# A change to a kernel

A Trainium2 kernel in raw Bass for eight cores. Each change is traced through the code before it is run; then its result is given, and at the end why.

## The inputs

From the reference program:

~~~python
D_MODEL = 2048
BATCH = 4
SEQ = 2048
DEPTH = 1
D_MIX = D_MODEL
ATTN_WIDTH = D_MIX // 2
GMLP_WIDTH = D_MIX - ATTN_WIDTH
ATTN_HEAD_DIM = 128
N_ATTN_HEADS = ATTN_WIDTH // ATTN_HEAD_DIM
DIFF_HALF = ATTN_HEAD_DIM // 2
ROPE_DIM = DIFF_HALF // 4
ROPE_THETA = 500000.0
N_GMLP_HEADS = 8
GMLP_HEAD_DIM = GMLP_WIDTH // N_GMLP_HEADS
CHUNK = 128
Q_BLOCK = 128
QK_WIDTH = N_ATTN_HEADS * 2 * DIFF_HALF
IN_WIDTH = 2 * QK_WIDTH + ATTN_WIDTH + 2 * GMLP_WIDTH
D_FF = 5632
CONV_WIDTH = 3
PLE_DIM = 256
EPS = 1e-6
kernel_name = "hybrid_diffattn_gmlp_convffn_encoder"
def setup_inputs(seed: int = 0) -> dict:
    key = jax.random.key(seed)
    ks = jax.random.split(key, 24)
    f32 = jnp.float32
    nrm = lambda k, shape, s: jax.random.normal(k, shape, f32) * s
    gain = lambda k, shape: 1.0 + 0.05 * jax.random.normal(k, shape, f32)
    L = DEPTH
    x = jax.random.normal(ks[0], (BATCH, SEQ, D_MODEL), f32)
    p = jax.random.normal(ks[1], (DEPTH, BATCH, SEQ, PLE_DIM), f32)
    positions = jnp.broadcast_to(jnp.arange(SEQ, dtype=jnp.int32), (BATCH, SEQ))
    return {
        "x": x,
        "p": p,
        "positions": positions,
        "g_mix": gain(ks[2], (L, D_MODEL)),
        "w_in": nrm(ks[3], (L, D_MODEL, IN_WIDTH), D_MODEL ** -0.5),
        "lambda_q1": nrm(ks[4], (L, DIFF_HALF), 0.1),
        "lambda_k1": nrm(ks[5], (L, DIFF_HALF), 0.1),
        "lambda_q2": nrm(ks[6], (L, DIFF_HALF), 0.1),
        "lambda_k2": nrm(ks[7], (L, DIFF_HALF), 0.1),
        "g_subln": gain(ks[8], (L, ATTN_HEAD_DIM)),
        "gmlp_ln_g": gain(ks[9], (L, GMLP_WIDTH)),
        "gmlp_ln_b": nrm(ks[10], (L, GMLP_WIDTH), 0.02),
        "w_spatial": nrm(ks[11], (L, N_GMLP_HEADS, CHUNK, CHUNK), CHUNK ** -0.5),
        "b_spatial": gain(ks[12], (L, N_GMLP_HEADS, CHUNK)),
        "w_out": nrm(ks[13], (L, D_MIX, D_MODEL), D_MIX ** -0.5),
        "g_ffn": gain(ks[14], (L, D_MODEL)),
        "w_up": nrm(ks[15], (L, D_MODEL, 2 * D_FF), D_MODEL ** -0.5),
        "conv_w": nrm(ks[16], (L, CONV_WIDTH, 2 * D_FF), CONV_WIDTH ** -0.5),
        "conv_b": nrm(ks[17], (L, 2 * D_FF), 0.02),
        "w_down": nrm(ks[18], (L, D_FF, D_MODEL), D_FF ** -0.5),
        "g_ple": gain(ks[19], (L, D_MODEL)),
        "w_ple_gate": nrm(ks[20], (L, D_MODEL, D_MODEL), D_MODEL ** -0.5),
        "w_ple_up": nrm(ks[21], (L, PLE_DIM, D_MODEL), PLE_DIM ** -0.5),
        "g_final": gain(ks[22], (D_MODEL,)),
    }
~~~

## The kernel

This version passes the check below. Parts that the changes do not touch are left out, as marked.

~~~python
import itertools
import math
import types
from contextlib import ExitStack
import numpy as np
import concourse.bass as bass
import concourse.mybir as mybir
from concourse.bass_utils import run_bass_kernel_spmd
F32 = mybir.dt.float32
BF16 = mybir.dt.bfloat16
I32 = mybir.dt.int32
AF = mybir.ActivationFunctionType
# ... lines 13 to 15 left out
S = 2048
NOWN = 1024
DFF = 5632
EPS = 1e-6
# ... lines 20 to 31 left out
class Reg:
    __slots__ = ("w", "r", "name")
    def __init__(self, name=""):
        self.w = None
        self.r = {}
        self.name = name
class DSem:
    def __init__(self, sem):
        self.sem = sem
        self.cnt = 0
class Eng:
    def __init__(self, name):
        self.name = name
        self.items = []
        self.sem = None
        self.cnt = 0
# ... lines 48 to 50 left out
class Plan:
    def __init__(self, sems):
        self.pool = list(sems)
# ... lines 54 to 57 left out
    def new_dsem(self):
        d = DSem(self.newsem())
        self.dsems.append(d)
        return d
    def _waits(self, e, reads, writes):
        deps = {}
        def add(tok):
            if tok is None:
                return
            sem, val = tok
            k = id(sem)
            if k in deps:
                if deps[k][1] < val:
                    deps[k] = (sem, val)
            else:
                deps[k] = (sem, val)
# ... lines 74 to 80 left out
        for k, (sem, val) in deps.items():
# ... lines 82 to 86 left out
            waits.append((sem, val))
# ... lines 88 to 97 left out
    def op(self, en, fn, reads=(), writes=(), inc=True):
        e = self.E[en]
        if e.sem is None or (e.cnt >= EPOCH and not e.pending):
            e.sem = self.newsem()
            e.owned.add(id(e.sem))
            e.cnt = 0
        waits = self._waits(e, reads, writes)
        tok = (e.sem, e.cnt + 1)
        e.items.append((waits, _freeze(fn), ("inc", e.sem) if inc else None))
        if inc:
            e.cnt += 1
            e.pending = False
        else:
            e.pending = True
        self._mark(tok, reads, writes)
    def dma(self, en, fn, dsem, reads=(), writes=(), after=()):
        e = self.E[en]
        waits = self._waits(e, reads, list(writes) + list(after))
        dsem.cnt += 16
        tok = (dsem.sem, dsem.cnt)
        e.items.append((waits, _freeze(fn), ("dma", dsem.sem)))
        self._mark(tok, reads, writes)
    def inherit(self, new, olds):
        for o in olds:
            for tok in ([o.w] if o.w else []) + list(o.r.values()):
                k = id(tok[0])
                if k not in new.r or new.r[k][1] < tok[1]:
                    new.r[k] = tok
    def barrier(self, engines=("pe", "act", "dve", "pool", "sp")):
        toks = []
        for n, e in self.E.items():
            assert not e.pending
            if e.sem is not None and e.cnt > 0:
                toks.append((e.sem, e.cnt))
        for d in self.dsems:
            if d.cnt > 0:
                toks.append((d.sem, d.cnt))
        for n in engines:
            e = self.E[n]
            waits = []
            for sem, val in toks:
                k = id(sem)
# ... lines 140 to 144 left out
                waits.append((sem, val))
            if waits:
                e.items.append((waits, None, None))
    def replay(self, en, eng):
        for waits, fn, post in self.E[en].items:
            for sem, val in waits:
                eng.wait_ge(sem, val)
# ... lines 152 to 157 left out
NB = 342
BLK = ((0, 342), (342, 342), (684, 342))
NT = 1026
def build_nc():
    nc = bass.Bass("TRN2", target_bir_lowering=False, dynamic_dma_scratch_size=4096)
    def din(name, shape, dt=F32):
        return nc.dram_tensor(name, list(shape), dt, kind="ExternalInput").ap()
    xo_d = din("xo", [2, 8, 128, 1024])
    xa_d = din("xa", [2, 8, 128, 1024])
    xh_d = din("xh", [2, 128, 1024])
# ... lines 168 to 182 left out
    wo_d = din("wo", [16, 128, 2048])
# ... lines 184 to 187 left out
    y_d = nc.dram_tensor("y", [16, 128, NOWN], F32, kind="ExternalOutput").ap()
    TOTAL = 225000 // 4
    with ExitStack() as es:
        big = es.enter_context(nc.sbuf_tensor("big", [128, TOTAL], F32))
        ps = es.enter_context(nc.psum_tensor("ps", [128, 8, 512], F32))
        sems = [es.enter_context(nc.semaphore("s%d" % i)) for i in range(100)]
        P = Plan(sems)
        off = [0]
        def carve(nbytes):
            o = off[0]
            off[0] += (nbytes + 31) // 32 * 32
            assert off[0] <= TOTAL * 4, off[0]
            return o
        def V(o, dt, *dims):
            n = 1
            for d_ in dims:
                n *= d_
            assert o % 4 == 0
            if dt == F32 or dt == I32:
                ap = big[:, o // 4:o // 4 + n]
                if dt == I32:
                    ap = ap.bitcast(I32)
            else:
                ap = big[:, o // 4:o // 4 + (n + 1) // 2].bitcast(BF16)
                if n % 2:
                    ap = ap[:, 0:n]
            if len(dims) == 2:
                ap = ap.rearrange("p (a b) -> p a b", a=dims[0])
            elif len(dims) == 3:
                ap = ap.rearrange("p (a b c) -> p a b c", a=dims[0], b=dims[1])
            return ap
        Z1 = carve(36864)
        Z2 = carve(32768)
        Z3 = carve(32768)
        Z5 = carve(32768)
        Z4 = carve(16640)
        Z6 = carve(16640)
        NW = 6
        ZW = carve(NW * 4096)
        ZT = carve(2 * 4128)
        ZR = carve(4128)
        ZRO = carve(4128)
# ... lines 230 to 235 stand in the diff
        lams = V(carve(32), F32, 8)
        neglam = lams[:, 4:5]
        wsTb = V(carve(2048), BF16, 8, 128)
        cw = V(carve(1408), F32, 88, 4)
        rtok = V(carve(96), F32, 24)
        stat = V(carve(512), F32, 128)
        ZQ = carve(1376)
        invf = V(carve(32), F32, 8)[:, 0:1]
        xga = V(Z1, BF16, 16, 1152)
        xgb = V(Z2, BF16, 16, 1024)
        kT = V(Z3, BF16, 8, 2048)
# ... lines 247 to 254 left out
        TC = V(ZT, F32, 1032)
        TS = V(ZT + 4128, F32, 1032)
        rown = V(ZR, F32, 1032)
        roth = V(ZRO, F32, 1024)
        KS = [V(ZS + i * 2080, BF16, 1040) for i in range(3)]
        KB = [V(ZS + i * 1040, BF16, 512) for i in range(6)]
        RT = [V(Z6 + 8256 + i * 2048, F32, 512) for i in range(4)]
        TO = [V(Z4 + i * 4096, F32, 1024) for i in range(2)]
        posi = V(Z4 + 8192, I32, NT)
        ang = V(Z4 + 12304, F32, NT)
        angk = V(Z6, F32, NT)
        angi = V(Z6 + 4128, I32, NT)
        gel = V(Z2, BF16, 9, 1024)
        biash = V(Z2 + 18432, F32, 8, 128)
        ut = [V(Z2 + 22528 + i * 4128, F32, 1032) for i in range(2)]
# ... lines 270 to 284 stand in the diff
        hg = V(Z5 - 64, BF16, 16, NT)
        ACT_O = [Z3 + i * 2048 for i in range(15)] + [Z4 + i * 2048 for i in range(16)]
        hf = [V(ZT + i * 4128, F32, 1032) for i in range(2)]
        ta = [V(ZR, F32, 1024), V(ZS, F32, 1024)]
        sgb = [V(ZS + 4096, BF16, 1024), V(ZE, BF16, 1024)]
        rffn = V(ZRO, F32, 1032)
        Rb = [Reg("bank%d" % i) for i in range(8)]
        R_c = Reg("const")
# ... lines 293 to 299 left out
        def pe(out, lhsT, rhs, start, stop, reads, writes, inc):
            P.op("pe", lambda e: e.matmul(out, lhsT=lhsT, rhs=rhs, start=start, stop=stop), reads=reads, writes=writes, inc=inc)
        def act(out, in_, func, reads, writes, **kw):
            P.op("act", lambda e: e.activation(out=out, in_=in_, func=func, **kw), reads=reads, writes=writes)
        def tt(out, a, b, op, reads, writes, en="dve"):
            P.op(en, lambda e: e.tensor_tensor(out=out, in0=a, in1=b, op=op), reads=reads, writes=writes)
        def stt(out, a, sc, b, op0, op1, reads, writes):
            P.op("dve", lambda e: e.scalar_tensor_tensor(out=out, in0=a, scalar=sc, in1=b, op0=op0, op1=op1), reads=reads, writes=writes)
        def tsc(out, a, s1, s2, op0, op1, reads, writes, en="dve"):
            if s2 is None:
                P.op(en, lambda e: e.tensor_scalar(out=out, in0=a, scalar1=s1, scalar2=None, op0=op0), reads=reads, writes=writes)
            else:
                P.op(en, lambda e: e.tensor_scalar(out=out, in0=a, scalar1=s1, scalar2=s2, op0=op0, op1=op1), reads=reads, writes=writes)
        def cpy(out, a, reads, writes, en="dve"):
            P.op(en, lambda e: e.tensor_copy(out=out, in_=a), reads=reads, writes=writes)
        WU = []
        def four(w, a, b):
            return [w[a, u] for u in range(4)] if b is None else [w[t] for t in range(a, b)]
# ... lines 318 to 325 stand in the diff
            gr.append((a0_, n_))
            a0_ += n_
        ffn_order = []
        for gi, (p0, npr) in enumerate(gr):
            ffn_order += [("up", gi, p) for p in range(p0 + (1 if gi else 0), p0 + npr)]
            if gi + 1 < len(gr):
                ffn_order.append(("up", gi + 1, gr[gi + 1][0]))
            ffn_order.append(("down", gi, 0))
        for kind, gi, p in ffn_order:
            if kind == "up":
                WU += [wup_d[p], wup_d[44 + p]]
            else:
# ... lines 338 to 343 stand in the diff
                self.once = once
                self.reg = Reg("w")
                self.ds = P.new_dsem()
        wfree = [Slot(ZW + i * 4096) for i in range(NW)]
        wlive = []
        wnext = [0]
        wuse = [0]
        def pump(limit=1000, reads=()):
            while wfree and wnext[0] < min(limit, len(WU)):
                sl = wfree.pop(0)
                src = WU[wnext[0]]
                wnext[0] += 1
                dst = V(sl.o, BF16, 2048) if len(src.shape) == 2 else V(sl.o, BF16, src.shape[1], 128)
                P.dma("pool", lambda e: e.dma_start(out=dst, in_=src), sl.ds, reads=reads, writes=[sl.reg])
                wlive.append(sl)
        def take(n=1):
            got = wlive[wuse[0]:wuse[0] + n]
            assert len(got) == n
            wuse[0] += n
# ... lines 363 to 373 stand in the diff
            P.dma(en, lambda e: e.dma_start(out=dst, in_=src), P.new_dsem(), writes=[cr[nm]], after=after)
        cload("gcols", gcols, gcols_d)
        DS_x = [P.new_dsem() for _ in range(4)]
        x_i = [0]
        sq_i = [0]
        R_XS = [Reg() for _ in range(4)]
        R_SQ = [Reg() for _ in range(2)]
        R_ACC = [Reg(), Reg()]
        R_xgb = [[Reg() for _ in range(16)] for _ in range(2)]
        R_xga = [[Reg() for _ in range(16)] for _ in range(3)]
        x_q = []
        def x_issue(src):
# ... lines 386 to 388 left out
            P.dma("sp", lambda e: e.dma_start(out=XS[s], in_=src), DS_x[s], writes=[R_XS[s]])
            x_q.append(s)
        def load_piece(c0, dst, R_dst, a, i):
# ... lines 392 to 395 left out
            tsc(dst[:, k1, c0:c0 + 512], xs[:, 1, :], gcols[:, 0, k1:k1 + 1], None, ALU.mult, None, [R_XS[s], cr["gcols"]],
# ... lines 397 to 399 left out
            else:
# ... lines 401 to 403 left out
                tt(ACC[a], ACC[a], SQ[q], ALU.add, [R_SQ[q]], [R_ACC[a]])
            if i == 7:
                tt(ACC[a][:, 0:512], ACC[a][:, 0:512], ACC[a][:, 512:1024], ALU.add, [], [R_ACC[a]])
        def load_halo(a, i):
# ... lines 408 to 415 left out
            P.op("dve", lambda e: e.tensor_reduce(out=dst, in_=SQ[q].rearrange("p (k n) -> p n k", k=8), axis=AX.X, op=ALU.add),
                 reads=[R_SQ[q]], writes=[R_ACC[a]])
            if i == 1:
                tt(ACC[a][:, 0:128], ACC[a][:, 0:128], ACC[a][:, 128:256], ALU.add, [], [R_ACC[a]])
                for k in range(1, 16):
                    R_xga[2][k] = R_xga[2][0]
        def lnexp(dst, R_dst):
            act(dst, dst, AF.Ln, [], [R_dst])
            act(dst, dst, AF.Exp, [], [R_dst], scale=-0.5)
        def rstd_bcast(acc, R_acc, n, dst, R_dst, b, scale=1.0 / D):
            pe(ps[:, b, 0:n], onesf, acc, True, True, [R_acc, R_c], [Rb[b]], True)
            tsc(dst, ps[:, b, 0:n], scale, EPS, ALU.mult, ALU.add, [Rb[b]], [R_dst])
            lnexp(dst, R_dst)
        def rstd_tok(acc, R_acc, ntile, t0, R_dst, b):
            for t in range(ntile):
                pe(ps[:, b, t:t + 1], acc[:, t * 128:(t + 1) * 128], onesf[:, 0:1], True, True, [R_acc, R_c], [Rb[b]], t == ntile - 1)
            dst = rtok[:, t0:t0 + ntile]
            tsc(dst, ps[:, b, 0:ntile], 1.0 / D, EPS, ALU.mult, ALU.add, [Rb[b]], [R_dst])
# ... lines 434 to 436 left out
        def lambdas():
            for i in range(2):
                tt(lamt[:, i, :], lamv[:, 2 * i, :], lamv[:, 2 * i + 1, :], ALU.mult, [cr["lamv"]], [R_lam])
                P.op("dve", lambda e: e.tensor_reduce(out=lams[:, i:i + 1], in_=lamt[:, i, :], axis=AX.X, op=ALU.add), writes=[R_lam])
            act(lams[:, 2:4], lams[:, 0:2], AF.Exp, [], [R_lam])
            tt(lams[:, 4:5], lams[:, 3:4], lams[:, 2:3], ALU.subtract, [], [R_lam])
            tsc(lams[:, 4:5], lams[:, 4:5], -0.2, None, ALU.add, None, [], [R_lam])
            tsc(gsubc, gsubc, 0.8, None, ALU.mult, None, [cr["gsub"]], [R_lam])
        def table_steps(which, n, tabs, rstd, R_r, R_t):
# ... lines 446 to 448 left out
            P.inherit(cr["pos"], R_XS + [R_ang])
            P.dma("sp", lambda e: e.dma_start(out=pi, in_=pos_d[which]), P.new_dsem(), writes=[cr["pos"]])
            yield
            cpy(a, pi, [cr["pos"]], [R_ang])
            tsc(a, a, invf, None, ALU.mult, None, [cr["invf"]], [R_ang])
# ... lines 454 to 476 left out
        R_KS = [Reg() for _ in range(3)]
        DS_k = [P.new_dsem() for _ in range(3)]
# ... lines 479 to 482 left out
        def move(st, R_st, ds, pieces, n, dstT, R_list, col, after):
            rg = Reg()
            for d0, hh, s0, m in pieces:
                P.dma("sp", lambda e: e.dma_start(out=dstT[d0:d0 + m, hh, col:col + n], in_=st[s0:s0 + m, 0:n]), ds,
                      reads=[R_st], after=after)
                R_list[hh].append(rg)
            rg.w = (ds.sem, ds.cnt)
# ... lines 490 to 529 left out
        R_tca = [Reg()]
        R_kT = [[[] for _ in range(8)] for _ in range(2)]
# ... lines 532 to 534 left out
        DS_kb = [P.new_dsem() for _ in range(6)]
# ... lines 536 to 548 left out
        def k_mm(t, blk, b):
# ... lines 550 to 552 left out
            wt = V(kslots[t].o, BF16, 16, 128)
# ... lines 554 to 651 left out
        for _ in steps:
# ... lines 653 to 665 left out
        P.dma("sp", lambda e: e.dma_start(out=biash, in_=bsb_d), P.new_dsem(), writes=[R_bias])
        for r in R_KS:
            P.inherit(r, R_KB)
        TB = [(0, 1, 2), (3, 4, 5)]
# ... lines 670 to 693 left out
        TB = [(0, 1, 2), (3, 4, 5)]
        def b3(ap, m=NB):
            return ap[:, 0:3 * m].rearrange("p (a b) -> p a b", a=3)
        def gu_tile(t):
            (sl,) = take()
            wt = V(sl.o, BF16, 16, 128)
            bs = TB[t % 2]
# ... lines 701 to 708 left out
        def spatial_bias():
            for i in range(2):
                pe(ps[:, 4 + i, :], onesb, wsTb[:, 4 * i:4 * i + 4, :].rearrange("p a b -> p (a b)"), True, True, [R_c, cr["wsT"]],
                   [Rb[4 + i]], True)
                for k in range(4):
                    hh = 4 * i + k
                    stt(biash[:, hh, :], ps[:, 4 + i, k * 128:(k + 1) * 128], lncols[:, 1, hh:hh + 1], biash[:, hh, :], ALU.mult, ALU.add,
# ... lines 716 to 722 left out
        tsc(mr, bnmv[:, :, 1], EPS, None, ALU.add, None, [], [R_bn])
        lnexp(mr, R_bn)
        R_RQ = [R_ut[0], R_ut[1], Reg(), Reg()]
        vn_work = list(range(9))
        def vn_hook():
            for t in vn_work[:2]:
                P.op("dve", lambda e: e.tensor_scalar(out=gel[:, t, :], in0=gel[:, t, :], scalar1=bnmv[:, t, 0:1], scalar2=mr[:, t:t + 1],
                                                      op0=ALU.subtract, op1=ALU.mult), reads=[R_bn], writes=[R_gel[t]])
            del vn_work[:2]
        RQ = [ut[0], ut[1], V(ZRO + 640, F32, 342), V(ZRO + 640 + 1376, F32, 342)]
        for r in (R_RQ[2], R_RQ[3]):
            P.inherit(r, R_roth)
        R_qb = [[Reg() for _ in range(3)] for _ in range(8)]
        sp_i = [0]
        def spatial_mm():
# ... lines 738 to 745 left out
            stt(sx.rearrange("p (a b) -> p a b", a=4), ps[:, b, :].rearrange("p (a b) -> p a b", a=4), lncols[:, 0, hh:hh + 1],
                biash[:, hh, :].unsqueeze(1).broadcast_to([128, 4, 128]), ALU.mult, ALU.add, [Rb[b], R_bias, cr["lncols"]], [R_sx])
# ... lines 748 to 752 left out
        def q_mm(t):
            (sl0[t],) = take()
            wt = V(sl0[t].o, BF16, 16, 128)
            bs = TB[t % 2]
            for bi, (x0, m) in enumerate(BLK):
                for kc in range(16):
                    pe(ps[:, bs[bi], 0:m], wt[:, kc, :], xga[:, kc, x0:x0 + m], kc == 0, kc == 15, [sl0[t].reg] + xra(x0, m, kc),
                       [Rb[bs[bi]]], kc == 15)
# ... lines 761 to 764 left out
        pa, ra = ps[:, 0:3, 0:NB], [Rb[0], Rb[1], Rb[2]]
        pb, rb = ps[:, 3:6, 0:NB], [Rb[3], Rb[4], Rb[5]]
        tt(b3(ut[0]), pa, b3(TC), ALU.mult, ra + R_tca, [R_ut[0]])
        tt(b3(ut[1]), pa, b3(TS), ALU.mult, ra + R_tca, [R_ut[1]])
        for bi, (x0, m) in enumerate(BLK):
            for which, (tab, base, s, op) in enumerate(((TS, 0, s1, ALU.subtract), (TC, 1, s2, ALU.add))):
                tmp, R_tmp = RQ[2 + which], R_RQ[2 + which]
                tt(tmp, ps[:, 3 + bi, 0:NB], tab[:, x0:x0 + m], ALU.mult, [Rb[3 + bi]] + R_tca, [R_tmp])
                if which == 0:
                    tt(KS[s][:, x0:x0 + m], ut[0][:, x0:x0 + m], tmp, ALU.subtract, [R_ut[0], R_tmp], [R_KS[s]])
                else:
                    tt(KS[s][:, x0:x0 + m], tmp, ut[1][:, x0:x0 + m], ALU.add, [R_ut[1], R_tmp], [R_KS[s]])
        move(KS[s1], R_KS[s1], DS_k[s1], rope_pieces(0), NT, qT, R_qm, 0, oldx)
        move(KS[s2], R_KS[s2], DS_k[s2], rope_pieces(1), NT, qT, R_qm, 0, oldx)
        for t in range(2, 8):
            q_mm(t)
            s = kslot()
            bs = TB[t % 2]
            tt(b3(KS[s]), ps[:, bs[0]:bs[0] + 3, 0:NB], b3(rown), ALU.mult, [Rb[i] for i in bs] + R_rown, [R_KS[s]])
            move(KS[s], R_KS[s], DS_k[s], rest_pieces(t - 2), NT, qT, R_qm, 0, oldx)
# ... lines 785 to 787 left out
        def spatial_halo():
            for hh in range(8):
                pe(ps[:, 7, 2 * hh:2 * hh + 2], gel[:, 8, hh * 128:(hh + 1) * 128], wsTb[:, hh, 0:2], True, True, [R_gel[8], cr["wsT"]], [Rb[7]],
                   hh == 7)
            hx = ut[0][:, 0:16].rearrange("p (a b) -> p a b", a=8)
            tt(hx, ps[:, 7, 0:16].rearrange("p (a b) -> p a b", a=8), lncols[:, 0, :].unsqueeze(2).broadcast_to([128, 8, 2]), ALU.mult,
               [Rb[7], cr["lncols"]], [R_ut[0]])
            tt(hx, hx, biash[:, :, 0:2], ALU.add, [R_bias], [R_ut[0]])
            tt(mixG[:, :, 1024:1026], mixG[:, :, 1024:1026], hx, ALU.mult, [R_ut[0]], R_u)
# ... lines 797 to 803 stand in the diff
            P.dma("sp", lambda e: e.dma_start(out=h[:, 2 * i:2 * i + 2, 512:684], in_=src_h[1][i][:, :, 0:172]), DS_h[i], after=oldh)
            for j in (2 * i, 2 * i + 1):
                for b in range(2):
                    R_h[j][b].w = (DS_h[i].sem, DS_h[i].cnt)
        def h_last(i, gate, after=()):
            P.dma("sp", lambda e: e.dma_start(out=h[:, 2 * i:2 * i + 2, 684:1024], in_=src_h[1][i][:, :, 172:512]), DS_h[i],
# ... lines 810 to 838 stand in the diff
        units = [(b, hh) for b in range(3) for hh in range(8)]
        LAG = 2
        for i in range(2):
            P.op("dve", lambda e: e.memset(qz[i], 0.0), writes=[R_qz[i]])
        def q_pad(u):
            b, hh = units[u]
            for c in range(2):
                cpy(qz[u % 2][64 * c:64 * c + 64, c, :], qT[64 * c:64 * c + 64, hh, b * NB:(b + 1) * NB], R_qm[hh] + [R_qb[hh][b]],
                    [R_qz[u % 2]])
        q_pad(0)
        def emit_qk(k):
            u, kt = k // 16, k % 16
            b, hh = units[u]
            s = k % 2
# ... lines 853 to 859 stand in the diff
            (b, hh), kt = units[k // 16], k % 16
            p = k % NP
# ... lines 862 to 895 stand in the diff
            tt(OO, XO[:, 0, :], LA[:, 0, :], ALU.mult, [R_XO, R_la], [R_oo])
# ... lines 897 to 906 stand in the diff
            else:
                act(RM, RM, AF.Exp, [], [R_rm], scale=-0.5)
        def post_out(u):
            b, hh = units[u]
            stt(mixA[:, hh, b * NB:(b + 1) * NB], OO, gsubc, RM, ALU.mult, ALU.mult, [R_oo, R_rm, R_lam], [R_qb[hh][b]])
        later_sq = []
        def flush_sq(n=100):
            while later_sq and n > 0:
                later_sq.pop(0)()
                n -= 1
        def add_sq(b, j, hd):
            ha = hacc[:, b * NB:(b + 1) * NB]
            if j == 0:
                act(ha, hd, AF.Square, [R_h[j][b]], [R_hacc[b]])
            else:
                act(hsq, hd, AF.Square, [R_h[j][b]], [R_hsq])
                tt(ha, ha, hsq, ALU.add, [R_hsq], [R_hacc[b]])
        def wout_gen(b, ob, late=None):
            for j in range(16):
                (sl,) = take()
                wt = V(sl.o, BF16, 16, 128)
                bk = ob[j % len(ob)]
                for n_, kc in enumerate(list(range(8, 16)) + list(range(8))):
                    src = mixA if kc < 8 else mixG
                    rr = [R_qb[kc][b]] if kc < 8 else [R_u[kc - 8]]
                    pe(ps[:, bk, 0:NB], wt[:, kc, :], src[:, kc % 8, b * NB:(b + 1) * NB], n_ == 0, n_ == 15, [sl.reg] + rr, [Rb[bk]],
                       n_ == 15)
                    if n_ == 15:
                        release([sl])
                        hd = h[:, j, b * NB:(b + 1) * NB]
                        tt(hd, hd, ps[:, bk, 0:NB], ALU.add, [Rb[bk]], [R_h[j][b]])
                        if late is not None:
                            late(j, hd)
                        else:
                            later_sq.append(lambda b=b, j=j, hd=hd: add_sq(b, j, hd))
                    yield 1
        def fill(gen, n):
            for _ in range(n):
                if next(gen, None) is None:
                    break
# ... lines 947 to 967 stand in the diff
                elif not sp_done[0]:
                    spatial_halo()
                    sp_done[0] = True
# ... lines 971 to 988 stand in the diff
                if 1 <= u <= 4:
                    h_first(u - 1, gate)
# ... lines 991 to 1013 stand in the diff
        for r in R_hg:
            P.inherit(r, oldk)
        hacc2 = LA[:, 1, :]
        hq = [RM, LA[:, 0, :]]
        R_r0, R_r1 = Reg(), Reg()
        R_hq = [R_rm, R_r0]
# ... lines 1020 to 1038 stand in the diff
                rr = [R_qb[kc][2]] if kc < 8 else [R_u[kc - 8]]
                pe(ps[:, bk, 0:NB], wt[:, kc, :], src[:, kc % 8, 2 * NB:NT], n_ == 0, n_ == 15, [sl.reg] + rr, [Rb[bk]], n_ in (14, 15))
            if n1 == 16:
                release([sl])
# ... lines 1043 to 1081 stand in the diff
                pe(ps[:, bk, 0:NB], onesf, acc, True, True, [Ra, R_c], [Rb[bk]], True)
                tsc(rffn[:, b * NB:(b + 1) * NB], ps[:, bk, 0:NB], 1.0 / D, EPS, ALU.mult, ALU.add, [Rb[bk]], [R_rf])
            lnexp(rffn[:, 0:NT], R_rf)
        R_hf = [Reg(), Reg()]
        R_ta = [Reg(), Reg()]
        R_sg = [Reg(), Reg()]
        R_act = [Reg() for _ in range(31)]
        actb = [V(o, BF16, 1024) for o in ACT_O]
        for r in R_hf:
            P.inherit(r, R_P)
        P.inherit(R_ta[0], [R_rm, R_r0, R_r1])
        P.inherit(R_ta[1], [R_XO, R_oo] + R_P)
        P.inherit(R_sg[0], [R_XO, R_oo] + R_P)
        for i in range(31):
            P.inherit(R_act[i], oldk + wonce if i < 15 else [r for l in R_qb for r in l] + [r for l in R_qm for r in l] + R_u)
# ... lines 1097 to 1099 left out
            P.op("pool", lambda e: e.memset(hf[i][:, 0:1], 0.0), writes=[R_hf[i]])
        first_tile = [True]
        def up_pair(p):
            slot = p % 31
            for sel in range(2):
                (sl,) = take()
                wt = V(sl.o, BF16, 16, 128)
                blk = sel * 44 + p
                s = f_i[0] % 2
# ... lines 1109 to 1117 stand in the diff
                    ffn_rstd()
                    P.inherit(R_sg[1], R_hacc)
                tt(hf[s][:, 1:1 + NT].rearrange("p (a b) -> p a b", a=3), ps[:, bs[0]:bs[0] + 3, 0:NB], b3(rffn), ALU.mult,
                   [Rb[i] for i in bs] + [R_rf], [R_hf[s]])
                act(ta[s], hf[s][:, 1:1025], AF.Identity, [R_hf[s], cr["cw"]], [R_ta[s]], scale=cw[:, blk, 1:2], bias=cw[:, blk, 3:4])
                stt(ta[s], hf[s][:, 0:1024], cw[:, blk, 0:1], ta[s], ALU.mult, ALU.add, [R_hf[s], cr["cw"]], [R_ta[s]])
                stt(ta[s], hf[s][:, 2:1026], cw[:, blk, 2:3], ta[s], ALU.mult, ALU.add, [R_hf[s], cr["cw"]], [R_ta[s]])
                if sel == 0:
                    act(sgb[p % 2], ta[s], AF.Silu, [R_ta[s]], [R_sg[p % 2]])
                else:
                    tt(actb[slot], ta[s], sgb[p % 2], ALU.mult, [R_ta[s], R_sg[p % 2]], [R_act[slot]])
        PB = [(6, 7), (0, 1), (2, 3), (4, 5)]
        R_xp = [Reg() for _ in range(16)]
        xp = V(Z5, BF16, 16, 1024)
        sqb = hf
        sq2 = [V(ZT, F32, 1024), V(ZT + 4128, F32, 1024)]
# ... lines 1134 to 1136 left out
        def sumsq(j):
            hd = h[:, j, 0:1024]
            if j == 0:
                act(hac3, hd, AF.Square, [R_h[j][0]], [R_ta[0]])
            else:
                act(sq2[j % 2], hd, AF.Square, [R_h[j][0]], [R_hf[j % 2]])
                tt(hac3, hac3, sq2[j % 2], ALU.add, [R_hf[j % 2]], [R_ta[0]])
        def down(gi, last):
            p0, npr = gr[gi]
            if last:
                for r in R_xp:
                    P.inherit(r, R_hg)
            for j in range(16):
                (sl,) = take()
                wt = V(sl.o, BF16, npr, 128)
                bs = PB[dn_i[0] % 4]
                dn_i[0] += 1
                for i in range(npr):
                    slot = (p0 + i) % 31
                    for bk in range(2):
                        pe(ps[:, bs[bk], :], wt[:, i, :], actb[slot][:, bk * 512:(bk + 1) * 512], i == 0, i == npr - 1,
                           [sl.reg, R_act[slot]], [Rb[bs[bk]]], i == npr - 1)
                release([sl])
                tt(h2(j), h2(j), ps[:, bs[0]:bs[0] + 2, :], ALU.add, [Rb[bs[0]], Rb[bs[1]]], [R_h[j][0], R_h[j][1], R_h[j][2]])
                if last:
                    act(xp[:, j, :], h[:, j, 0:1024], AF.Copy, [R_h[j][0], cr["gcols"]], [R_xp[j]], scale=gcols[:, 2, j:j + 1])
# ... lines 1163 to 1167 left out
        for kind, gi, p in ffn_order:
            if kind == "up":
                up_pair(p)
                if done_dn[0] == 2:
                    ups_after[0] += 1
                    if ups_after[0] == 4:
                        cload("pT", pTb, pT_d, "pool", after=R_act[15:31])
                        cload("wpu", wpu, wpu_d, "pool", after=R_act[15:31])
# ... lines 1176 to 1179 left out
        R_gt = [Reg() for _ in range(4)]
        for r in R_gt:
            P.inherit(r, R_act[15:31])
        for i in range(8):
            sl = Slot(Z3 + i * 4096)
            P.inherit(sl.reg, R_act[0:15] + R_hg)
            wfree.append(sl)
        for i in range(2):
            sl = Slot(Z4 + 20480 + i * 4096)
            P.inherit(sl.reg, R_act[15:31])
            wfree.append(sl)
        pump()
        wgs = take(16)
        def blk_rstd(bk, b):
            c0 = bk * 512
            pe(ps[:, b, :], onesf, hac3[:, c0:c0 + 512], True, True, [R_hc[bk], R_c], [Rb[b]], True)
            tsc(rffn[:, c0:c0 + 512], ps[:, b, :], 1.0 / D, EPS, ALU.mult, ALU.add, [Rb[b]], [R_rb[bk]])
# ... lines 1197 to 1199 left out
        R_hb = [[Reg() for _ in range(16)] for _ in range(2)]
        R_s2 = [Reg() for _ in range(2)]
        for bk in range(2):
# ... lines 1203 to 1216 left out
        DS_y = [P.new_dsem() for _ in range(4)]
# ... lines 1218 to 1248 left out
        for bk in range(2):
            c0 = bk * 512
            for j in range(16):
                wt = V(wgs[j].o, BF16, 16, 128)
# ... lines 1253 to 1280 left out
        for n_, e_ in P.E.items():
            assert not e_.pending, n_
        with nc.Block() as block:
            @block.tensor
            def _(eng):
                P.replay("pe", eng)
            @block.scalar
            def _(eng):
                P.replay("act", eng)
            @block.vector
            def _(eng):
                P.replay("dve", eng)
            @block.gpsimd
            def _(eng):
                P.replay("pool", eng)
            @block.sync
            def _(eng):
                P.replay("sp", eng)
    return nc
def make_in_maps(inp):
# ... lines 1301 to 1328 left out
    bs = sq("b_spatial")
# ... lines 1330 to 1368 left out
~~~

## The check

Each version is built for the chip and then run in the instruction-level simulator with its race detector on. The run must end, and the outputs must be finite and agree with the reference within bounds. A version can fail by a data race, a semaphore race, a deadlock, NaN or inf, wrong values, a read of memory that it has not written, or a refusal by the build. The simulator fills memory that was never written with NaN and refuses most reads of bytes that still belong to an earlier tile.

## Change 1, to the kernel above

~~~diff
--- before.py
+++ after.py
@@ -230,6 +230,7 @@
         ZS = carve(3 * 2080)
         onesf = V(carve(512), F32, 128)
         onesb = V(carve(256), BF16, 128)
+        selw = [V(carve(256), BF16, 128) for _ in range(2)]
         gcols = V(carve(256), F32, 4, 16)
         lncols = V(carve(64), F32, 2, 8)
         gsubc = V(carve(32), F32, 8)[:, 0:1]
@@ -270,15 +271,16 @@
         to = Z5 + 16384
         lamv = V(to + 160, F32, 4, 64)
         lamt = V(to + 1184, F32, 2, 64)
-        Pb = [V(o, BF16, 2, NB) for o in [ZT + i * 1368 for i in range(6)] + [ZS + 4104]]
+        ZH = [Z1 + 4104 * j + 2736 for j in range(8)]
+        Pb = [V(o, BF16, 2, NB) for o in [ZT + i * 1368 for i in range(6)] + [ZS + 4104] + ZH[0:5]]
         NP = len(Pb)
         XO = V(ZS, F32, 2, NB)
         OO = V(ZS + 2736, F32, NB)
         qz = [V(o, BF16, 2, NB) for o in (ZRO + 2052, carve(1376))]
         R0, R1, RM = [V(ZR + i * 1368, F32, NB) for i in range(3)]
         LA = V(ZR, F32, 2, NB)
-        S3 = [V(ZRO + i * 684, BF16, NB) for i in range(3)]
-        RS = RM
+        S3 = [[V(ZRO + i * 684, BF16, NB) for i in range(3)], [V(o, BF16, NB) for o in (ZH[5], ZH[5] + 684, ZH[6])]]
+        RS = V(ZH[7], F32, NB)
         hsq = V(ZQ, F32, NB)
         h = V(Z1, F32, 16, NT)
         ZE = Z1 + 65664
@@ -318,8 +320,9 @@
         WU += four(wk_d, 2, 8) + four(wv_d, 0, None) + four(wk_d, 0, 2) + four(wv_d, 1, None)
         WU += four(wu_d, 0, 4) + four(wgv_d, 0, None) + four(wu_d, 4, 8) + four(wgv_d, 1, None)
         WU += [wq_d[t] for t in range(8)]
-        for _ in range(3):
+        for _ in range(2):
             WU += [wo_d[t] for t in range(16)]
+        WU += [wo_d[t] for t in list(range(8, 16)) + list(range(8))]
         gr = []
         a0_ = 0
         for n_ in GROUPS:
@@ -338,6 +341,7 @@
                 p0, npr = gr[gi]
                 WU += [wdn_d[j, :, p0:p0 + npr, :] for j in range(16)]
         WU += [wg_d[t] for t in range(16)]
+        W_LAST = 8 + 8 + 16 + 8 + 32
         class Slot:
             def __init__(self, o, once=False):
                 self.o = o
@@ -363,11 +367,15 @@
             return got
         def release(sls):
             for sl in sls:
-                if not sl.once:
+                if not (sl.once and wuse[0] > W_LAST):
                     wfree.append(sl)
             pump()
         P.op("dve", lambda e: e.memset(onesf, 1.0), writes=[R_c])
         P.op("dve", lambda e: e.memset(onesb, 1.0), writes=[R_c])
+        P.op("dve", lambda e: e.memset(selw[0], 0.0), writes=[R_c])
+        P.op("dve", lambda e: e.memset(selw[1], 0.0), writes=[R_c])
+        for g in range(4):
+            P.op("dve", lambda e: e.memset(selw[g % 2][32 * g:32 * g + 32, :], 1.0 / 32), writes=[R_c])
         cr = {}
         def cload(nm, dst, src, en="sp", after=()):
             cr[nm] = Reg(nm)
@@ -797,7 +805,7 @@
         R_h = [[Reg() for _ in range(3)] for _ in range(16)]
         oldh = R_xga[0] + R_xga[1] + R_xga[2] + oldb + R_gel + R_ut + [R_bias]
         DS_h = [P.new_dsem() for _ in range(8)]
-        DS_hh = P.new_dsem()
+        DS_hh = [P.new_dsem() for _ in range(2)]
         src_h = [[xa_d[bk, i].rearrange("p (a b) -> p a b", a=2) for i in range(8)] for bk in range(2)]
         def h_first(i, gate):
             P.dma("sp", lambda e: e.dma_start(out=h[:, 2 * i:2 * i + 2, 0:512], in_=src_h[0][i]), DS_h[i], after=gate + oldh)
@@ -810,29 +818,23 @@
                   reads=[R_h[2 * i][0]], after=gate + list(after) + oldh)
             for j in (2 * i, 2 * i + 1):
                 R_h[j][2].w = (DS_h[i].sem, DS_h[i].cnt)
-        def h_tail(after):
-            for i in range(2):
-                src = xh_d[i].rearrange("p (a b) -> p a b", a=8)[:, :, 0:2]
-                P.dma("sp", lambda e: e.dma_start(out=h[:, 8 * i:8 * i + 8, 1024:1026], in_=src), DS_hh, after=list(after) + oldh)
-            for j in range(16):
-                R_h[j][2].r = {0: (DS_hh.sem, DS_hh.cnt)}
-        SM = h[:, 0, 684:1026]
-        LB = [h[:, 1, 684:1026], h[:, 2, 684:1026]]
-        R_sm, R_la, R_lb, R_yb = Reg(), Reg(), Reg(), Reg()
-        DS_l, DS_yb = P.new_dsem(), P.new_dsem()
-        for r in (R_sm, R_lb):
-            P.inherit(r, oldh)
+        def h_tail(i, after=()):
+            src = xh_d[i].rearrange("p (a b) -> p a b", a=8)[:, :, 0:2]
+            P.dma("sp", lambda e: e.dma_start(out=h[:, 8 * i:8 * i + 8, 1024:1026], in_=src), DS_hh[i], after=list(after) + oldh)
+            for j in range(8 * i, 8 * i + 8):
+                R_h[j][2].r = {0: (DS_hh[i].sem, DS_hh[i].cnt)}
         R_P = [Reg() for _ in range(NP)]
         for r in R_P:
-            P.inherit(r, R_tca + R_KS)
+            P.inherit(r, R_tca + R_KS + oldh)
         R_XO, R_oo, R_qz = Reg(), Reg(), [Reg(), Reg()]
         for r in [R_XO, R_oo]:
             P.inherit(r, R_KS)
-        R_s3, R_rm, R_hsq = [Reg() for _ in range(3)]
-        R_rs = R_rm
+        R_s3, R_rs, R_la, R_rm, R_hsq = [Reg(), Reg()], Reg(), Reg(), Reg(), Reg()
+        P.inherit(R_rs, oldh)
+        P.inherit(R_s3[1], oldh)
         for r in (R_la, R_rm):
             P.inherit(r, R_rown)
-        for r in [R_s3] + R_qz:
+        for r in [R_s3[0]] + R_qz:
             P.inherit(r, [R_bn] + R_roth + R_RQ[2:])
         hacc = V(ZE, F32, 684)
         R_hacc = [Reg(), Reg()]
@@ -853,7 +855,7 @@
             rq = R_kT[0][hh] if kt < 8 else R_kT[1][hh]
             for c in range(2):
                 pe(ps[:, 2 * s + c, 0:NB], kT[:, hh, kt * 128:(kt + 1) * 128], qz[u % 2][:, c, :], True, True,
-                   (rq if kt in (0, 8) else []) + [R_qz[u % 2]], [Rb[2 * s + c]], c == 1)
+                   rq + [R_qz[u % 2]], [Rb[2 * s + c]], c == 1)
             p = k % NP
             act(Pb[p], ps[:, 2 * s:2 * s + 2, 0:NB], AF.Exp, [Rb[2 * s], Rb[2 * s + 1]], [R_P[p]], scale=0.125)
         def emit_av(k):
@@ -862,34 +864,27 @@
             for c in range(2):
                 pe(ps[:, 4 + c, 0:NB], Vt[:, kt, hh * 128:(hh + 1) * 128], Pb[p][:, c, :], kt == 0, kt == 15,
                    [R_P[p], R_V[kt][hh // 4]], [Rb[4 + c]], c == 1)
-            if kt % 4 == 3:
-                for w in range(8):
+            if kt % 8 == 7:
+                for w in range(16):
                     g = w % 4
-                    pp = (k - 3 + w // 2) % NP
-                    pe(ps[32 * g:32 * g + 32, 6, 0:NB], onesb[:, 0:32], Pb[pp][:, w % 2, :], kt == 3 and w < 4, kt == 15 and w >= 4,
-                       [R_P[pp], R_c], [Rb[6]], w == 7)
+                    pp = (k - 7 + w // 2) % NP
+                    pe(ps[32 * g:32 * g + 32, 6, 0:NB], onesb[:, 0:32], Pb[pp][:, w % 2, :], kt == 7 and w < 4, kt == 15 and w >= 12,
+                       [R_P[pp], R_c], [Rb[6]], w == 15)
             if kt == 15:
                 cpy(XO, ps[:, 4:6, 0:NB], [Rb[4], Rb[5]], [R_XO])
-                cpy(SM, ps[:, 6, 0:NB], [Rb[6]], [R_sm])
-                yb = y_d[0, 4 * (k // 16 % 2):4 * (k // 16 % 2) + 4, 0:NB]
-                P.dma("sp", lambda e: e.dma_start(out=yb, in_=h[0:128:32, 0, 684:1026]), DS_yb, reads=[R_sm], writes=[R_yb])
-                P.dma("sp", lambda e: e.dma_start(out=LA, in_=yb[0:2, :].partition_broadcast(128)), DS_l, reads=[R_yb], writes=[R_la])
-                P.dma("sp", lambda e: e.dma_start(out=h[:, 1:3, 684:1026], in_=yb[2:4, :].partition_broadcast(128)), DS_l, reads=[R_yb],
-                      writes=[R_lb])
-                R_la.w = R_lb.w = (DS_l.sem, DS_l.cnt)
-        def split3(src, rr):
-            cpy(S3[0], src, rr, [R_s3])
-            tt(RS, src, S3[0], ALU.subtract, rr + [R_s3], [R_rs])
-            cpy(S3[1], RS, [R_rs], [R_s3])
-            tt(S3[2], RS, S3[1], ALU.subtract, [R_rs], [R_s3])
-        def sum3(w):
-            for i in range(3):
-                pe(ps[:, 7, 0:NB], w, S3[i], i == 0, i == 2, [R_s3, R_c], [Rb[7]], i == 2)
-        def post_add(u):
-            for c in range(2):
-                tt(LA[:, c, :], LA[:, c, :], LB[c], ALU.add, [R_lb], [R_la])
-        def post_ln(u):
-            act(LA, LA, AF.Ln, [], [R_la])
+                split3(ps[:, 6, 0:NB], [Rb[6]], 0)
+        def split3(src, rr, i):
+            S, Rs = S3[i], R_s3[i]
+            cpy(S[0], src, rr, [Rs])
+            tt(RS, src, S[0], ALU.subtract, rr + [Rs], [R_rs])
+            cpy(S[1], RS, [R_rs], [Rs])
+            tt(S[2], RS, S[1], ALU.subtract, [R_rs], [Rs])
+        def sum3(w, i):
+            for n in range(3):
+                pe(ps[:, 6, 0:NB], w, S3[i][n], n == 0, n == 2, [R_s3[i], R_c], [Rb[6]], n == 2)
+        def post_ln(u, c):
+            sum3(selw[c], 0)
+            act(LA[:, c, :], ps[:, 6, 0:NB], AF.Ln, [Rb[6]], [R_la])
         def post_exp(u):
             act(LA, LA, AF.Exp, [], [R_la], scale=-1.0)
         def post_o(u):
@@ -897,10 +892,10 @@
             stt(LA[:, 1, :], XO[:, 1, :], neglam, LA[:, 1, :], ALU.mult, ALU.mult, [R_XO, R_lam], [R_la])
             tt(OO, OO, LA[:, 1, :], ALU.add, [R_la], [R_oo])
             tt(RM, OO, OO, ALU.mult, [R_oo], [R_rm])
-            split3(RM, [R_rm])
+            split3(RM, [R_rm], 1)
         def post_b(u):
-            sum3(onesb)
-            tsc(RM, ps[:, 7, 0:NB], 1.0 / 128, EPS, ALU.mult, ALU.add, [Rb[7]], [R_rm])
+            sum3(onesb, 1)
+            tsc(RM, ps[:, 6, 0:NB], 1.0 / 128, EPS, ALU.mult, ALU.add, [Rb[6]], [R_rm])
         def post_rs(u, i):
             if i == 0:
                 act(RM, RM, AF.Ln, [], [R_rm])
@@ -947,21 +942,22 @@
         sp_done = [False]
         wonce = []
         gen = itertools.chain(wout_gen(0, [7]), wout_gen(1, [7]))
-        FILL = [0, 0, 3, 2, 2, 2, 2, 2, 3, 2, 2, 2, 2, 3, 3, 2]
+        FILL = [1, 1, 1, 1, 2, 1, 1, 1, 1, 1, 1, 2, 1, 1, 0, 0]
         nstep = 16 * 24
         for k in range(nstep + LAG):
             u, st = k // 16, k % 16
-            if u == 23 and st == 0:
-                for i in range(7):
-                    sl = Slot(Z3 + i * 4096, True)
-                    P.inherit(sl.reg, R_kT[0][i] + R_kT[1][i])
-                    wfree.append(sl)
-                    wonce.append(sl.reg)
+            if u >= 17 and st == 0:
+                i = u - 17
+                sl = Slot(Z3 + i * 4096, True)
+                P.inherit(sl.reg, R_kT[0][i] + R_kT[1][i])
+                wfree.append(sl)
+                wonce.append(sl.reg)
                 pump()
             if k < nstep:
                 emit_qk(k)
-            nf = FILL[st] if 9 <= u < 24 else 0
-            fill(gen, nf - nf // 2)
+            fl = 9 <= u < 24
+            if fl:
+                fill(gen, FILL[2 * st % 16])
             if u < 9 and st in (3, 8, 12):
                 if sp_i[0] < 16:
                     spatial_mm()
@@ -971,18 +967,17 @@
                     for r in R_hacc:
                         P.inherit(r, R_ut)
             ka = k - LAG
-            if u >= 2 and st == 1:
-                post_b(u - 2)
             if ka >= 0 and ka % 16 != 0:
                 if ka % 16 == 1:
                     emit_av(ka - 1)
                 emit_av(ka)
-            fill(gen, nf // 2)
+            if fl:
+                fill(gen, FILL[2 * st % 16 + 1])
             if u >= 24:
                 continue
             if u < 23 and st == 9:
                 q_pad(u + 1)
-            if st in (12, 14):
+            if st in (2, 12):
                 flush_sq(1)
             gate = [R_P[k % NP]]
             if st == 6:
@@ -991,23 +986,27 @@
                 elif 7 <= u <= 8:
                     h_first(2 * u - 10, gate)
                     h_first(2 * u - 9, gate)
-                elif 10 <= u < 16:
-                    h_last(u - 8, gate)
+                elif 10 <= u < 14:
+                    h_last(u - 6, gate)
+                    if u == 13:
+                        h_tail(1)
             if u >= 1:
-                if st == 8:
-                    post_add(u - 1)
+                if st == 5:
+                    post_ln(u - 1, 0)
+                if st == 7:
+                    post_ln(u - 1, 1)
                 if st == 10:
-                    post_ln(u - 1)
-                if st == 11:
                     post_exp(u - 1)
                 if st == 11:
                     post_o(u - 1)
             if u >= 2:
                 if st == 3:
+                    post_b(u - 2)
+                if st == 6:
                     post_rs(u - 2, 0)
-                if st == 4:
+                if st == 8:
                     post_rs(u - 2, 1)
-                if st == 5:
+                if st == 9:
                     post_out(u - 2)
         oldk = [r for l in (R_kT[0] + R_kT[1]) for r in l] + [r for l in R_V for r in l]
         R_hg = [Reg() for _ in range(16)]
@@ -1020,19 +1019,20 @@
         def hg_copy(j):
             act(hg[:, j, 0:2 * NB], h[:, j, 0:2 * NB], AF.Copy, [R_h[j][0], R_h[j][1], cr["gcols"]], [R_hg[j]], scale=gcols[:, 1, j:j + 1])
         def late(j, hd):
-            if j == 0:
+            if j == OJ[0]:
                 act(hacc2, hd, AF.Square, [R_h[j][2]], [R_r1])
             else:
                 act(hq[j % 2], hd, AF.Square, [R_h[j][2]], [R_hq[j % 2]])
                 tt(hacc2, hacc2, hq[j % 2], ALU.add, [R_hq[j % 2]], [R_r1])
             act(hg[:, j, 2 * NB:NT], hd, AF.Copy, [R_h[j][2], cr["gcols"]], [R_hg[j]], scale=gcols[:, 1, j:j + 1])
         lsl = {}
-        def wl(j, n0, n1):
+        def wl(m, n0, n1):
+            j = OJ[m]
             if n0 == 0:
-                (lsl[j],) = take()
-            sl = lsl[j]
+                (lsl[m],) = take()
+            sl = lsl[m]
             wt = V(sl.o, BF16, 16, 128)
-            bk = j % 6
+            bk = m % 6
             for n_ in range(n0, n1):
                 kc = (n_ + 8) % 16
                 src = mixA if kc < 8 else mixG
@@ -1043,39 +1043,46 @@
                 hd = h[:, j, 2 * NB:NT]
                 tt(hd, hd, ps[:, bk, 0:NB], ALU.add, [Rb[bk]], [R_h[j][2]])
                 late(j, hd)
+        OJ = list(range(8, 16)) + list(range(8))
+        fill(gen, 10)
+        post_b(22)
         post_rs(22, 0)
         post_rs(22, 1)
         post_out(22)
+        fill(gen, 8)
+        post_ln(23, 0)
+        fill(gen, 8)
+        post_ln(23, 1)
         fill(gen, 1000)
-        post_add(23)
         for i in range(2):
-            h_last(i, [], [R_sm, R_lb])
-        h_tail([R_sm, R_lb])
-        post_ln(23)
+            h_last(i, [], R_P)
         post_exp(23)
         post_o(23)
         flush_sq()
-        for j in range(8):
+        for j in OJ[:6]:
             hg_copy(j)
-        for j in range(4):
-            wl(j, 0, 15)
+        for n in range(4):
+            wl(n, 0, 15)
         post_b(23)
+        for i in range(2, 4):
+            h_last(i, [], R_P + [R_rs, R_s3[1]])
+        h_tail(0, R_P + [R_rs, R_s3[1]])
         post_rs(23, 0)
         post_rs(23, 1)
         post_out(23)
         for r in (R_r0, R_r1):
             P.inherit(r, [R_la])
-        for j in range(8, 16):
+        for j in OJ[6:]:
             hg_copy(j)
-        for j in range(4, 6):
-            wl(j, 0, 15)
-        for j in range(6):
-            wl(j, 15, 16)
-        for j in range(6, 16):
-            wl(j, 0, 16)
+        for n in range(4, 6):
+            wl(n, 0, 15)
+        for n in range(6):
+            wl(n, 15, 16)
+        for n in range(6, 16):
+            wl(n, 0, 16)
         R_rf = Reg("rffn")
         def ffn_rstd():
-            P.inherit(R_rf, [R_s3] + R_qz)
+            P.inherit(R_rf, [R_s3[0]] + R_qz)
             for b in range(3):
                 acc, Ra = (hacc[:, b * NB:(b + 1) * NB], R_hacc[b]) if b < 2 else (hacc2, R_r1)
                 bk = 6 + b % 2
@@ -1109,9 +1116,9 @@
                 f_i[0] += 1
                 bs = TB[s]
                 for bi, (x0, m) in enumerate(BLK):
-                    for kc in range(16):
-                        pe(ps[:, bs[bi], 0:m], wt[:, kc, :], hg[:, kc, x0:x0 + m], kc == 0, kc == 15, [sl.reg, R_hg[kc]], [Rb[bs[bi]]],
-                           kc == 15)
+                    for n_, kc in enumerate(OJ):
+                        pe(ps[:, bs[bi], 0:m], wt[:, kc, :], hg[:, kc, x0:x0 + m], n_ == 0, n_ == 15, [sl.reg, R_hg[kc]], [Rb[bs[bi]]],
+                           n_ == 15)
                 release([sl])
                 if first_tile[0]:
                     first_tile[0] = False
~~~

### Trace

1. The diff, in order.
 - Adds `selw`, 2 x 256 bytes.
 - `Pb` grows from 7 to 12 buffers, five of them in `ZH[0:5]`. A second `S3` set goes to `ZH[5]` and `ZH[6]`, and `RS` goes to `ZH[7]`.
 - The third round of `wo_d` is loaded in the order 8..15, 0..7. `W_LAST` lets once-slots be reused.
 - Memsets fill `selw`. `DS_hh` becomes two semaphores. `h_tail` takes an index.
 - The DRAM bounce through `yb` goes; `split3` and `sum3(selw[c])` on bank 6 replace it.
 - The sums run every 8 key tiles. `emit_qk` reads `rq` on every tile.
 - `FILL` is rewritten and indexed `2 * st % 16`. Once-slots appear one per unit from u=17.
 - The post steps move: ln to 5 and 7, `post_b` to 3, rs to 6 and 8, `post_out` to 9.
 - The tail is reordered by `OJ`, and `up_pair` walks `OJ`.

2. Space. The large zones sum to 168448. ZW makes 193024, ZT 201280, ZR 205408, ZRO 209536 and ZS 215776. onesf, onesb and selw make 217056. gcols, lncols, gsubc and lams make 217440; wsTb 219488; cw 220896; rtok 220992; stat 221504; ZQ 222880; invf 222912; the qz carve 224288. The limit is 225000. It fits on the printed carves.

3. Does `ZH` collide with h? `ZH[j]` is row j of h, columns 684 to 1025, 1368 bytes, and `Pb` needs 2*342*2 = 1368. The highest byte is Z1+32832, inside Z1, where xga lived. `P.inherit(r, R_tca + R_KS + oldh)` carries the xga reads. During the units, `h_last(u - 6)` for u=10..13 gives i=4..7, rows 8..15, and `h_tail(1)` covers the same rows. Rows 0..3 load in the tail after `R_P`. Rows 4..7 and `h_tail(0)` load after `post_b(23)`, with `R_rs` and `R_s3[1]` in the wait list. The aliasing closes.

4. Is the ring of 12 deep enough? At kt=7 the sum reads tiles k-7..k while `emit_qk` has already written up to k+2. That is 10 live slots of 12. The last sum at kt=15 has the same span.

5. Does bank 6 lose its partial sums? Unit u accumulates from kt=7, emitted at st 9, to kt=15, emitted at st 1 of u+1, where `split3` reads it. The other users are `post_b` at st 3 and `post_ln` at 5 and 7, all between st 1 and st 9. The first round `w < 4` starts each quadrant once. The Trainium skill's PSUM page makes clearing per bank and 32-partition quadrant, so the four groups stay separate. `Rb[6]` orders PE with the readers.

6. Is `selw` right? Quadrants 0 and 2 sum component 0 (w % 2 = 0), and 1 and 3 sum component 1. `selw[g % 2]` has 1/32 on 32 identical rows, so each quadrant contributes its value once. 1/32 is exact in bf16. `S3[0]` is written at st 1 and read at 5 and 7.

7. Are once-slots safe? At u=17+i, all `emit_qk` of unit 16+i (head i, b=2) are emitted, and `rq` is now marked on every kt, so `inherit` gets the last PE token. WU has 16+16+8 = 40 items before `wo_d`, and 72 after two rounds, equal to `W_LAST`. The release of item 71 sees `wuse` = 72, so the 13 slots hold at most item 84, still third-round `wo_d` (72..87). After that once-slots are dropped, and `R_act` inherits `wonce` after all `wl` calls. Closed.

8. Does the filler keep behind the producer? `wout_gen` yields one step per matmul pass, kc in the order 8..15, 0..7, so step 16 (n_=15) reads `mixA[:, 7, ...]` under `R_qb[7][b]`. For b=0, head 7 is unit 7; `post_out(u - 2)` writes it at u=9. The old call stood at st 5, the new one at `if st == 9`.
 The filler starts at u=9, st 0. New amounts per step are `FILL[2*st%16] + FILL[2*st%16+1]`: st0 1+1=2, st1 1+1=2, st2 2+1=3, st3 1+1=2, st4 1+1=2, st5 1+2=3, st6 1+1=2, st7 0. Running totals are 2, 4, 7, 9, 11, 14, 16, 16. Step 16 is emitted at st 6, three steps before `post_out(7)` at st 9.
 The old totals were st0 0, st1 0, st2 3, st3 5, st4 7, st5 9, st6 11, st7 13, st8 16, so the old read at st 8 came after the old write at st 5.

9. Could a register hold the matmul back? `_waits` knows only tokens already recorded. At st 6 `R_qb[7][0].w` has no token from `post_out(7)`, which is not yet planned. The matmul therefore runs first, and `post_out(7)` later waits on its read. It is an ordered read of the old contents, not a race.

10. What are the old contents? The definition of `mixA` is among the left-out lines. `q_pad` reads `qT` under the same `R_qb[hh][b]` that `post_out` writes. `R_act` covers Z4 and Z6 with only `R_qb`, `R_qm` and `R_u`, room for two 16416-byte buffers. This indicates that `mixA` shares `qT`. The bytes are then the rotated q of head 7, written and finite. If they did not share, and the bytes had never been written, the read would be of unwritten memory.

11. The size and the repeat. 32 steps per unit over u=9..16 are exactly 256, so b=1 starts at u=17, st 0, with the same totals: its step 16 at st 6 precedes `post_out(15)` at st 9. Output tile j=0 for columns 0..683 gets q in place of head 7's attention output. With 128 weights of scale 2048^-0.5 and values near 1, the error in h is about 0.3 per element for 128 features. j=1 onward is past st 9 and right. The residual stream keeps the error to y.

12. The tail. `post_out(22)` precedes `wl(n, 0, 15)`, which reads heads up to 6; head 7 is read by `wl(n, 15, 16)` after `post_out(23)`. `late` seeds `hacc2` at `OJ[0]`. Nothing further fails there.

13. Forecast. The buffers, bank 6 and the slots hold. The fault met is the matmul planned at u=9, st 6, ahead of `post_out(7)`, certain on every schedule because it lies in the planned order. It gives finite wrong numbers. A smaller possibility is a report of unwritten bytes, if `mixA` has its own memory.

Verdict before the run: it gives wrong values (chance of passing: 5 in 100).

### Result

The version failed with a data race.

~~~text
RaceCondition: Single-core race (core 0)
WRITE(big) without proper synchronization with prior op WRITE(big) that updates s49 to 16, but this WRITE only waited on s49 >= 0. The prior op is SDMA packets on SWDGE queue 0 (qPoolDynamic) engines 0,1,2,3,4,5,6,7,8,9,10,11,12,13,14,15 (#84 on engine 0).
Prior Instruction I-18301 :  PL DMACopy out=[dt.bfloat16@big_set+49152:[[112500, 128], [1, 2048]]] in=[dt.float32@wo_set+786432:[[2048, 128], [1, 2048]]] queue=qPoolDynamic mode=Copy oob_is_err=True cce_op=AluOpType.bypass single_packet=False ant_dge_precooked=False  update:S[s49]+=16
Current Instruction I-14460 : ACT Activation out=[dt.bfloat16@big_set+51168:[[112500, 128], [1, 684]]] in=[dt.float32@big_set:[[56250, 128], [1, 684]], 0, dt.float32@big_set+54280:[[56250, 128], [1, 1]], 0] func=ActivationFunctionType.Copy  update:S[s75]++1
~~~

## Trying a fix

The prior write is the Pool load of `wo_d[3]` (s49) at bf16 element 49152, byte 98304, which is `Z3 + 7 * 4096`. The current one is ACT's `hg_copy(0)` at element 51168, byte 102336, the start of `hg` at `Z5 - 64`. The load ends at 102400, so 64 bytes overlap. The loop runs to `nstep + LAG`, so `if u >= 17 and st == 0` also fires at u=24 and makes an eighth slot; the old code made seven. `R_hg` inherits `oldk`, not that slot. Bounding u keeps seven and needs no extra waits. The schedule holds a second fault: as step 8 found, the filler emits its head 7 matmul at u=9 and u=17, st 6, before `post_out` at st 9. Starting it eight steps later cures both rounds.

~~~diff
--- before.py
+++ after.py
@@ -947,5 +947,5 @@
         for k in range(nstep + LAG):
             u, st = k // 16, k % 16
-            if u >= 17 and st == 0:
+            if 17 <= u < 24 and st == 0:
                 i = u - 17
                 sl = Slot(Z3 + i * 4096, True)
@@ -956,5 +956,5 @@
             if k < nstep:
                 emit_qk(k)
-            fl = 9 <= u < 24
+            fl = 9 * 16 + 8 <= k < nstep
             if fl:
                 fill(gen, FILL[2 * st % 16])
~~~

Seven slots end at byte 98304, below `hg`, and six ring slots still suffice beside them. The filler's step 16 moves to u=9, st 14, and step 272 to u=17, st 14, both after `post_out`. Of 512 steps 464 fall in the loop; `fill(gen, 1000)` drains the other 48, so `wuse` still reaches 72 before `wl`. The main risk is a further ordering fault in left-out lines that the race hid. Chance of passing: 82 in 100.

The patched version passed the check.

The pass confirms that the reported race is gone with seven once-slots, in the simulator; the patched version was not run on a chip. The slot bound cures that fault and adds no wait. The later filler start puts `post_out` ahead of the head 7 matmul in both rounds, but no run tested that hunk alone. It moves 16 filler steps out of the loop. The count of 48 steps left for the tail is right, but `fill(gen, 1000)` does not drain them all: the calls with 10, 8 and 8 take 26, and it takes the last 22. Spreading `FILL` differently at u = 9 and 17 would be another place.

## Why change 1 failed

The deciding rule is the code's own: apart from `barrier`, only registers create waits, and `R_hg` knows nothing of the extra slot. Before the change, the counted loop `for i in range(7)` protected these bytes.

A chip would be harmed. If the DMA lands last it overwrites `hg`. If first, the copy spoils the weights: `wl(11)` reuses bank 5 behind DVE adds that need ACT squares queued after `hg_copy(0)`.

The trace in hindsight. Step 7 went wrong at "the 13 slots" and at "Closed"; its sentence on `emit_qk` is true. It ran i only to 6, without the last trip that `nstep + LAG` allows. The printed `u >= 17` has no upper bound, while `u >= 24` appears as a `continue` further down. There are 14 slots, and the last item held at that release is 85, still in the third round. Step 2 summed the large zones only as a total, though the printed carves give `Z3` and `Z5`; `hg`'s `Z5 - 64` was never compared with the slot ends, so step 12's "Nothing further fails there" is false.

Steps 8 and 9 recount correctly: step 16 of the filler is emitted at u = 9, st 6, before `post_out(7)` at st 9. The patched version lacks this fault. The wrong values that the fault would give are likely, but no run showed them; step 13 ranked them first and named no race, and its "the slots hold" is false.

To carry over. When slots are handed out one per loop trip instead of in a counted loop, run the last trip including the lag trips, and compare the last slot's end byte with every buffer that starts near it. Where they overlap, one of the two uses is a DMA's and the other a compute instruction's, and one of them is a write, the two uses must be ordered by a wait or an explicit drain.
